# A change to a kernel

A Trainium2 kernel in raw Bass for eight cores. Each change is traced through the code before it is run; then its result is given, and at the end why.

## The inputs

From the reference program:

~~~python
D_MODEL = 1024
BATCH = 16
SEQ = 2048
DEPTH = 1
EPS = 1e-6
POOL_WINDOWS = (2, 4, 8, 16)
N_POOL_GROUPS = len(POOL_WINDOWS)
POOL_WIDTH = D_MODEL // 2
POOL_GC = POOL_WIDTH // N_POOL_GROUPS
HEAD_DIM = 64
N_Q_HEADS = (D_MODEL // 2) // HEAD_DIM
N_KV_HEADS = 2
GROUP = N_Q_HEADS // N_KV_HEADS
ATTN_WIDTH = N_Q_HEADS * HEAD_DIM
KV_WIDTH = N_KV_HEADS * HEAD_DIM
WINDOW = 128
BLOCK = 128
NEG_INF = -1e30
ROPE_THETA = 500000.0
ROT_DIM = HEAD_DIM // 4
N_BRANCHES = 2
GATE_WIDTH = N_BRANCHES * D_MODEL
IN_SPLITS = (POOL_WIDTH, POOL_WIDTH + ATTN_WIDTH, POOL_WIDTH + ATTN_WIDTH + KV_WIDTH,
             POOL_WIDTH + ATTN_WIDTH + 2 * KV_WIDTH)
IN_WIDTH = POOL_WIDTH + ATTN_WIDTH + 2 * KV_WIDTH + GATE_WIDTH
D_FF = 4 * D_MODEL
def setup_inputs(seed: int = 0) -> dict:
    key = jax.random.key(seed)
    ks = jax.random.split(key, 16)
    nrm = jax.random.normal
    f32 = jnp.float32
    def gain(k):
        return 1.0 + 0.1 * nrm(k, (DEPTH, D_MODEL), f32)
    return {
        "x": nrm(ks[0], (BATCH, SEQ, D_MODEL), f32),
        "g_mix_pre": gain(ks[1]),
        "w_in": nrm(ks[2], (DEPTH, D_MODEL, IN_WIDTH), f32) * D_MODEL ** -0.5,
        "b_in": 0.02 * nrm(ks[3], (DEPTH, IN_WIDTH), f32),
        "w_pool": nrm(ks[4], (DEPTH, N_POOL_GROUPS, POOL_GC, POOL_GC), f32) * POOL_GC ** -0.5,
        "pool_scale": 1.0 + 0.1 * nrm(ks[5], (DEPTH, POOL_WIDTH), f32),
        "attn_sinks": 0.5 * nrm(ks[6], (DEPTH, N_Q_HEADS), f32),
        "w_branch_pool": nrm(ks[7], (DEPTH, POOL_WIDTH, D_MODEL), f32) * POOL_WIDTH ** -0.5,
        "w_branch_attn": nrm(ks[8], (DEPTH, ATTN_WIDTH, D_MODEL), f32) * ATTN_WIDTH ** -0.5,
        "w_out": nrm(ks[9], (DEPTH, D_MODEL, D_MODEL), f32) * D_MODEL ** -0.5,
        "g_mix_post": gain(ks[10]),
        "g_mlp_pre": gain(ks[11]),
        "w_up": nrm(ks[12], (DEPTH, D_MODEL, D_FF), f32) * D_MODEL ** -0.5,
        "w_down": nrm(ks[13], (DEPTH, D_FF, D_MODEL), f32) * D_FF ** -0.5,
        "g_mlp_post": gain(ks[14]),
    }
~~~

## The kernel

This version passes the check below. Parts that the changes do not touch are left out, as marked.

~~~python
import contextlib
import numpy as np
import concourse.bass as bass
import concourse.mybir as mybir
from concourse.bass_utils import run_bass_kernel_spmd
F32 = mybir.dt.float32
BF16 = mybir.dt.bfloat16
I32 = mybir.dt.int32
AF = mybir.ActivationFunctionType
ALU = mybir.AluOpType
AX = mybir.AxisListType
NCORES = 8
# ... lines 13 to 16 left out
T = 512
NT = TOK_PER_CORE // T
LAST = NT - 1
EPS = 1e-6
ROPE_THETA = 500000.0
MAGIC = 12582912.0
# ... lines 23 to 30 stand in the diff
        self.known = known
        self.seen = {}
        self.value = {}
        self.sem = {}
    def inc(self, sem, *key, by=1):
        self.value[sem] = self.value.get(sem, 0) + by
        self.seen[(sem,) + key] = (sem, self.value[sem])
        return self.sem[sem], by
    def same(self, sem, *key, as_):
        self.seen[(sem,) + key] = self.seen[as_]
    def ge(self, sem, *key):
        name, value = self.known[(sem,) + key] if self.known is not None else ("c_dve", 1)
        return self.sem[name], value
def build_once(known):
    nc = bass.Bass("TRN2", target_bir_lowering=False, dynamic_dma_scratch_size=4096)
    es = contextlib.ExitStack()
    ev = Events(known)
    inc, same, ge = ev.inc, ev.same, ev.ge
# ... lines 49 to 52 left out
    w_u = din("w_u", [128, 8, 512])
    w_mix = din("w_mix", [8, 128, 3072])
    w_pool = din("w_pool", [128, 4, 128])
    w_out = din("w_out", [128, 8, 1024])
    w_up = din("w_up", [32, 128, 1024])
    w_down = din("w_down", [32, 128, 1024])
# ... lines 59 to 69 left out
    s_wup = scratch("s_wup", [32, 128, 1024], BF16)
    s_wdn = scratch("s_wdn", [32, 128, 1024], BF16)
# ... lines 72 to 83 left out
    def sb(name, shape, dt):
        t = at(name, shape, dt, place[0])
        place[0] = (end[0] + 31) // 32 * 32
        return t
    zone_up = place[0]
    wqkv = sb("wqkv", [128, 8, 768], BF16)
    wu = sb("wu", [128, 8, 512], BF16)
    xin = sb("xin", [128, 2, 1024], F32)
    htok = sb("htok", [128, 2, 1024], BF16)
    up = sb("up", [128, 4, 528], F32)
    ptmp = sb("ptmp", [128, 2, 528], F32)
# ... lines 95 to 101 stand in the diff
    vb = sb("vb", [128, 8, 128], BF16)
    place[0] = zone_up + 65536
    zone_mix = place[0]
    wmix = sb("wmix", [128, 8, 3072], BF16)
    zone_dn = zone_mix + 32768
    hT = sb("hT", [128, 3, 8, 512], BF16)
    wout = sb("wout", [128, 8, 1024], BF16)
# ... lines 109 to 131 left out
    maskp_i = sb("maskp_i", [128, 128], I32)
    maskc = sb("maskc", [128, 128], BF16)
    maskp = sb("maskp", [128, 128], BF16)
    wpool = sb("wpool", [128, 4, 128], BF16)
# ... lines 136 to 144 stand in the diff
    tmpc = sb("tmpc", [128, 16], F32)
    wup = at("wup", [128, 32, 8, 128], BF16, zone_up)
# ... lines 147 to 162 left out
    pa = es.enter_context(nc.psum_tensor("pa", [128, 1024], F32))
    pb = es.enter_context(nc.psum_tensor("pb", [128, 1024], F32))
    ps = es.enter_context(nc.psum_tensor("ps", [128, 2, 2, 256], F32))
    pt = es.enter_context(nc.psum_tensor("pt", [128, 512], F32))
    pv = es.enter_context(nc.psum_tensor("pv", [128, 512], F32))
    ps_bank = [ps[:, n, :, :].rearrange("p a b -> p (a b)") for n in range(2)]
    bank = [pa[:, 0:512], pa[:, 512:1024], pb[:, 0:512], pb[:, 512:1024], ps_bank[0], ps_bank[1], pt[:], pv[:]]
    def bank16(h):
        return bank[h].bitcast(BF16).rearrange("p (j n) -> p j n", j=8)
    pt16 = bank16(6)
    ps_alt = pa[:, :].rearrange("p (k g n) -> p k g n", k=2, g=2)
    tmpn = gt[:].rearrange("p a b n -> p a (b n)")
    diffs = (diff_even, diff_odd)
    wpoolf = gt[:, 0, 0, :].rearrange("p (g c) -> p g c", g=4)
# ... lines 177 to 183 stand in the diff
        ev.sem[name] = es.enter_context(nc.semaphore("d_" + name))
    PRE, POST, MLP, FF = range(4)
# ... lines 186 to 198 stand in the diff
        r0 = n * T + b * 128
        return slice(r0, r0 + 128)
    def x_buffer(n, b):
        return xres[:, b % 2, :] if n < 2 and b >= 2 else xin[:, b % 2, :]
    def x_loaded(n, b):
# ... lines 204 to 212 stand in the diff
        return 0 if t < LAST - 1 or (b + LAST - t) % 2 == 0 else 2
    def sync_program(sp):
        def const(out, in_, sem, key=""):
            with nc.allow_non_contiguous_dma(reason="small constant load"):
                sp.dma_start(out=out, in_=in_).then_inc(*inc(sem, key, by=16))
        def load_x(n, b):
            if n == 1 or n == 2 and b < 2:
                sp.wait_ge(*ge("h", n - 1, b))
            elif n >= 2:
                sp.wait_ge(*ge("h", *divmod(n * 4 + b - 2, 4)))
            sp.dma_start(out=x_buffer(n, b), in_=x_d[rows(n, b), :]).then_inc(*inc(x_loaded(n, b), n, b, by=16))
# ... lines 224 to 230 stand in the diff
            if n >= 3 and b == 0:
                sp.wait_ge(*ge("ga_mm", n - 3, 7))
            s = n % 3
            sp.dma_start_transpose(out=hT[:, s, :, b * 128:(b + 1) * 128], in_=h_d[rows(n, b), :]).then_inc(
                *inc("ht%d" % (s * 4 + b), n, b, by=16))
        def load_res(t, b):
            if t > 0 or b >= 2:
                before = divmod(t * 4 + b - 2, 4)
                sp.wait_ge(*ge("xs%d" % (b % 2), *before))
                sp.wait_ge(*ge("h2", *before))
            else:
                sp.wait_ge(*ge("h", 1, 2 + b))
            sp.dma_start(out=xres[:, b % 2, :], in_=x_d[rows(t, b), :]).then_inc(*inc("rl%d" % (b % 2), t, b, by=16))
        def store_x1(t, b):
            sp.wait_ge(*ge("x1", t, b))
            sp.dma_start(out=x1_d[rows(t, b), :], in_=xres[:, b % 2, :]).then_inc(*inc("xs%d" % (b % 2), t, b, by=16))
        def store_h2(t, b):
# ... lines 248 to 258 stand in the diff
            for b in range(4):
                sp.wait_ge(*ge("hs%d" % (b % 2), t, b))
                sp.dma_start_transpose(out=h2T[:, t % 2, :, b * 128:(b + 1) * 128], in_=h2_d[rows(t, b), :]).then_inc(
                    *inc("h2t%d" % ((t % 2) * 4 + b), t, by=16))
        load_x(0, 0)
        const(gpre[:], g_mix_pre.partition_broadcast(128), "c_gpre")
        for b in range(1, 4):
            load_x(0, b)
# ... lines 267 to 269 left out
        const(wpoolf, w_pool, "c_small", "wpool")
# ... lines 271 to 283 stand in the diff
            if t == LAST - 1:
# ... lines 285 to 287 left out
            if t == LAST:
                sp.wait_ge(*ge("pv_mm", LAST, 7))
                sp.wait_ge(*ge("diff", LAST, 3))
# ... lines 291 to 295 left out
            if t >= 1:
# ... lines 297 to 302 stand in the diff
            if t >= 1:
                store_h2(t - 1, 3)
                load_res(t, 1)
            if t == LAST:
                sp.wait_ge(*ge("ba_mm", LAST, 7))
# ... lines 308 to 318 stand in the diff
                if 0 <= t < LAST and b >= 2:
                    store_h2(t, b - 2)
                if t >= 0 and b >= 2:
                    load_res(t, b)
# ... lines 323 to 327 left out
        sp.wait_ge(*ge("mixn", LAST, 3))
        sp.dma_start(out=gpost2[:], in_=g_mlp_post.partition_broadcast(128)).then_inc(*inc("gpost2", by=16))
# ... lines 330 to 344 left out
        for t in range(NT):
# ... lines 346 to 349 left out
            for b in range(4):
                n = t * 4 + b
                sp.wait_ge(*ge("y", t, b))
                sp.dma_start(out=y_d[rows(t, b), :], in_=xb[:, n % 3, :]).then_inc(*inc("ys%d" % (n % 3), n, by=16))
# ... lines 354 to 357 left out
    def tensor_program(pe):
# ... lines 359 to 362 left out
            freed_by[h] = released
# ... lines 364 to 370 stand in the diff
                lhsT = hT[:, n % 3, k, b * 128:(b + 1) * 128]
                pe.matmul(pb[:, 0:512], lhsT=lhsT, rhs=wqkv[:, k, 0:512], start=k == 0, stop=k == 7)
# ... lines 373 to 379 stand in the diff
                m = pe.transpose(bank16(h)[:, k, :], htok[:, b % 2, k * 128:(k + 1) * 128], ident[:])
            m.then_inc(*inc("h_tr", n, b))
        def qk_transposes(n, b):
            take(6, "qkev", n, b, 1)
            pe.wait_ge(*ge("rope", n, b, 3))
            pe.wait_ge(*ge("qkvp", n, b, 2))
            for g in range(5):
                m = pe.transpose(pt16[:, g, :], qkb[:, b % 2, g * 128:(g + 1) * 128], ident[:])
            m.then_inc(*inc("qk_tr", n, b))
        def pool_in(n, c):
# ... lines 390 to 396 stand in the diff
                m = pe.matmul(bank[in_bank(n, c)], lhsT=wu[:, k, c * 128:(c + 1) * 128], rhs=hT[:, n % 3, k, :], start=k == 0, stop=k == 7)
            m.then_inc(*inc("u_mm", n, c))
        def fuse(fo):
            take(0, "fused", fo)
            if fo == 0:
                pe.wait_ge(*ge("c_dve", "wpool"))
            for g in range(4):
                m = pe.matmul(bank[0][:, g * 128:(g + 1) * 128], lhsT=wpool[:, g, :],
                              rhs=wmix[:, fo, 2048 + g * 128:2048 + (g + 1) * 128], start=True, stop=True)
            m.then_inc(*inc("fuse_mm", fo))
        def scores(a, hs):
            tb, h = divmod(hs, 2)
            gb = block(a, hs)
# ... lines 410 to 426 stand in the diff
        def prob_transposes(a, hs):
            take(6, "ptm", a, hs, 1)
            pe.wait_ge(*ge("pn", a, hs))
            for j in range(4):
                m = pe.transpose(pt16[:, j, :], pn[:, j, :], ident[:])
            m.then_inc(*inc("pt_mm", a, hs))
        def values(a, hs):
            h = hs % 2
            gb = block(a, hs)
            take(7, "yat", a, hs)
            pe.wait_ge(*ge("ptm", a, hs, 1))
            parts = ([(ptp, (gb - 1) % 8)] if gb > 0 else []) + [(ptc, gb % 8)]
            for n, (probs, ks) in enumerate(parts):
                for kv in range(2):
                    r0 = kv * 64
# ... lines 442 to 446 left out
        def gate(t, fo, i):
# ... lines 448 to 451 left out
            for k in range(8):
                c0 = (k * 2 + i) * 128
                m = pe.matmul(bank[2 + i], lhsT=wmix[:, fo, c0:c0 + 128], rhs=hT[:, t % 3, k, :], start=k == 0, stop=k == 7)
            m.then_inc(*inc(name + "_mm", t, fo))
        def branch(t, fo, i):
# ... lines 457 to 464 left out
            for c in range(4):
                c0 = 2048 + (i * 4 + c) * 128
# ... lines 467 to 483 left out
        pe.wait_ge(*ge("c_dve", "ident"))
# ... lines 485 to 490 left out
        for t in range(-1, NT):
            a, n = t + 1, t + 2
            for fo in range(8):
# ... lines 494 to 499 left out
                elif fo == 0:
# ... lines 501 to 506 stand in the diff
                if a < NT and fo > 0:
                    prob_transposes(a, fo - 1)
                if t >= 0:
                    gate(t, fo, 1)
                    branch(t, fo, 0)
# ... lines 512 to 519 stand in the diff
                if a < NT and b == 0:
                    prob_transposes(a, 7)
                if n < NT:
                    if t >= 0 and b > 0:
                        qk_transposes(n, b - 1)
# ... lines 525 to 530 left out
        for t in range(NT):
# ... lines 532 to 542 left out
            for b in range(4):
# ... lines 544 to 547 left out
                for j in range(32):
                    if b == 0:
                        pe.wait_ge(*ge("act", t, j))
                    if t == 0 and b == 0 and j % 4 == 0:
                        pe.wait_ge(*ge("wl%d" % (8 + j // 4)))
# ... lines 553 to 556 left out
    def scalar_program(sc):
        def pre_square(n, b):
# ... lines 559 to 570 stand in the diff
                sc.wait_ge(*ge("diff", n - 1, c))
                sc.wait_ge(*ge("halo", n - 1))
            sc.activation(out=up[:, c, 16:528], in_=bank[in_bank(n, c)], func=AF.Identity, bias=bug[:, c:c + 1]).then_inc(*inc("u", n, c))
        def qk_evict(n, b):
            gb = (n % 4) * 4 + b
            sc.wait_ge(*ge("qk_tr", n, b))
# ... lines 577 to 583 stand in the diff
            if fo >= 2:
                sc.wait_ge(*ge("merged", t, fo - 2))
            elif t > 0:
                sc.wait_ge(*ge("x1", t - 1, 2 + fo))
            sc.activation(out=gt[:, fo % 2, i, :], in_=bank[2 + i], func=AF.Tanh, scale=0.5,
                          bias=bug[:, 4 + i * 8 + fo:5 + i * 8 + fo]).then_inc(*inc(name, t, fo))
        def exps(a, hs):
            sc.wait_ge(*ge("nm", a, hs))
# ... lines 592 to 601 stand in the diff
            if a >= 2 and hs == 0:
                sc.wait_ge(*ge("ba_mm", a - 2, 7))
            sc.copy(out=yattn[:, a % 2, 2 * h:2 * h + 2, tb * 128:(tb + 1) * 128],
                    in_=pv[:, h * 256:(h + 1) * 256].rearrange("p (g q) -> p g q", g=2)).then_inc(*inc("yat", a, hs))
        def fuse(fo):
            sc.wait_ge(*ge("fuse_mm", fo))
            sc.copy(out=wmix[:, fo, 2048:2560], in_=bank[0]).then_inc(*inc("fused", fo))
        def post_square(t, b):
            sc.wait_ge(*ge("wo_mm", t, b))
            if b >= 2:
                sc.wait_ge(*ge("x1", t, b - 2))
            two = pa if wo_pair(t, b) == 0 else pb
            sc.activation(out=tmpn[:, b % 2, :], in_=two[:, :], func=AF.Square, scale=1.0 / 32.0,
                          accum_out=stat(POST, t, b, 0)).then_inc(*inc("postsq", t, b))
        def x1_square(t, b):
            sc.wait_ge(*ge("x1", t, b))
            if t > 0 or b >= 2:
                sc.wait_ge(*ge("hs%d" % (b % 2), *divmod(t * 4 + b - 2, 4)))
            sc.activation(out=h2b[:, b % 2, :], in_=xres[:, b % 2, :], func=AF.Square, scale=1.0 / 32.0,
                          accum_out=stat(MLP, t, b, 0)).then_inc(*inc("x1sq", t, b))
        for name, tab in (("sint", sint), ("cost", cost)):
            sc.wait_ge(*ge("c_dve", name))
            sc.activation(out=tab[:], in_=angt, func=AF.Sin).then_inc(*inc("c_act", name))
        for b in range(4):
            pre_square(0, b)
            if b > 0:
                copy_hT(0, b - 1)
        copy_hT(0, 3)
# ... lines 630 to 637 stand in the diff
                if fo == 0 and t > 0:
# ... lines 639 to 650 stand in the diff
                    fuse(fo)
# ... lines 652 to 654 left out
                    gate(t, fo, 1)
# ... lines 656 to 664 stand in the diff
                if 0 <= t < LAST and b > 0:
                    post_square(t, b - 1)
# ... lines 667 to 673 stand in the diff
                    values(a, 7)
                if 0 <= t < LAST and b > 0:
                    x1_square(t, b - 1)
        for t in range(NT):
            for j in range(32):
# ... lines 679 to 687 left out
                sc.activation(out=rl[:, (t * 32 + j) % 3, :], in_=bank[4 + j % 4], func=AF.Relu).then_inc(*inc("relu", t, j))
            for b in range(4):
# ... lines 690 to 695 left out
                sc.activation(out=tmp2[:, b % 2, :], in_=two[:, :], func=AF.Square, scale=1.0 / 32.0,
                              accum_out=stat(FF, t, b, 0)).then_inc(*inc("ffsq", t, b))
    def vector_program(ve):
        step = [0]
        def after(m):
            step[0] += 1
            m.then_inc(*inc("c_dve", step[0]))
            ve.wait_ge(*ge("c_dve", step[0]))
            return ("c_dve", step[0])
        def norm(n, b):
            ve.wait_ge(*ge("rs", PRE, n, b))
            if n == 0 and b == 0:
                ve.wait_ge(*ge("c_gpre", ""))
            ve.scalar_tensor_tensor(out=htok[:, b % 2, :], in0=x_buffer(n, b), scalar=stat(PRE, n, b, 2), in1=gpre[:],
                                    op0=ALU.mult, op1=ALU.mult).then_inc(*inc("h", n, b))
        def qkv(n, b):
            gb = (n % 4) * 4 + b
# ... lines 713 to 717 left out
            ve.tensor_tensor(out=vb[:, gb % 8, :], in0=pb[:, 640:768], in1=bqkv[:, 640:768], op=ALU.add).then_inc(*inc("qkvp", n, b, 0))
            if n > 0 or b >= 2:
                before = divmod(n * 4 + b - 2, 4)
                ve.wait_ge(*ge("rope", *before, 3))
                ve.wait_ge(*ge("qk_tr", *before))
            heads = pb[:, 0:640].rearrange("p (h d) -> p h d", h=10)
            bias = bqkv[:, 0:640].rearrange("p (h d) -> p h d", h=10)
            ve.tensor_tensor(out=qkrot[:, b % 2, :, :], in0=heads[:, :, 0:16], in1=bias[:, :, 0:16],
                             op=ALU.add).then_inc(*inc("qkvp", n, b, 1))
# ... lines 727 to 747 stand in the diff
                ve.wait_ge(*ge("pv_mm", *divmod(a * 8 + hs - 1, 8)))
            ve.tensor_tensor(out=ptp[:], in0=pt16[:, 0:4, :], in1=maskp[:].unsqueeze(1).broadcast_to([128, 4, 128]),
                             op=ALU.mult).then_inc(*inc("ptm", a, hs, 0))
            ve.tensor_tensor(out=ptc[:], in0=pt16[:, 0:4, :], in1=maskc[:].unsqueeze(1).broadcast_to([128, 4, 128]),
# ... lines 752 to 761 stand in the diff
                ve.wait_ge(*ge(mm, t, fo))
                g = gt[:, fo % 2, i, :]
                ve.scalar_tensor_tensor(out=g, in0=g, scalar=1.0, in1=bank[i], op0=ALU.add, op1=ALU.mult).then_inc(*inc("t12", t, fo, i))
        def post_gain(t, b):
            two = pa if wo_pair(t, b) == 0 else pb
            ve.wait_ge(*ge("postsq", t, b))
            if t == 0 and b == 0:
                ve.wait_ge(*ge("c_gains", ""))
            ve.tensor_tensor(out=tmpn[:, b % 2, :], in0=two[:, :], in1=gpost[:], op=ALU.mult).then_inc(*inc("mixn", t, b))
        def residual(t, b):
            ve.wait_ge(*ge("rs", POST, t, b))
            ve.wait_ge(*ge("mixn", t, b))
            ve.wait_ge(*ge("rl%d" % (b % 2), t, b))
            ve.scalar_tensor_tensor(out=xres[:, b % 2, :], in0=tmpn[:, b % 2, :], scalar=stat(POST, t, b, 2), in1=xres[:, b % 2, :],
                                    op0=ALU.mult, op1=ALU.add).then_inc(*inc("x1", t, b))
# ... lines 777 to 780 left out
        def pool_diff(a, gi):
            w = 2 ** (gi + 1)
            cur = ptmp[:, WIN_LAST[gi], :]
            ve.wait_ge(*ge("win", a, gi, gi))
            diffT = diffs[a % 2]
            if a > 1:
                ve.wait_ge(*ge("bp_mm", a - 2, 7))
            m = ve.scalar_tensor_tensor(out=diffT[:, gi, :], in0=cur[:, 16:528], scalar=1.0 / w, in1=up[:, gi, 16:528],
                                        op0=ALU.mult, op1=ALU.subtract)
            if a % 4 != 0:
                m.then_inc(*inc("diff", a, gi))
                return
            m.then_inc(*inc("win_d", a, gi, 0))
            ve.tensor_tensor(out=tmpc[:, 0:15], in0=cur[:, 16:31], in1=invc[:, gi, 0:15], op=ALU.mult).then_inc(*inc("win_d", a, gi, 1))
            ve.wait_ge(*ge("win_d", a, gi, 1))
            ve.tensor_tensor(out=diffT[:, gi, 0:15], in0=tmpc[:, 0:15], in1=up[:, gi, 16:31], op=ALU.subtract).then_inc(*inc("diff", a, gi))
            ve.wait_ge(*ge("diff", a, gi))
        after(ve.memset(negs[:], NEG))
        ve.wait_ge(*ge("c_pool", "ident"))
        same("c_dve", "ident", as_=after(ve.tensor_copy(out=ident[:], in_=identf)))
        ve.wait_ge(*ge("c_pool", "pos"))
        after(ve.tensor_copy(out=posf, in_=posi))
# ... lines 803 to 805 left out
        c1 = 6.28125
# ... lines 807 to 815 left out
            same("c_dve", name, as_=after(ve.tensor_scalar(out=angt, in0=angt, scalar1=3.1415925, scalar2=-3.1415925,
                                                           op0=ALU.min, op1=ALU.max)))
        for b in range(4):
            norm(0, b)
        ve.wait_ge(*ge("c_pool", "mask"))
        after(ve.tensor_copy(out=maskp_i[:], in_=maskf[:, 0, :]))
        after(ve.tensor_copy(out=maskp[:], in_=maskf[:, 1, :]))
        after(ve.tensor_scalar(out=maskc[:], in0=maskp[:], scalar1=-1.0, scalar2=1.0, op0=ALU.mult, op1=ALU.add))
        after(ve.tensor_scalar(out=nsin[:], in0=sint[:], scalar1=-1.0, scalar2=None, op0=ALU.mult))
        ve.wait_ge(*ge("c_pool", "inv"))
        for gi in range(4):
            after(ve.tensor_copy(out=invc[:, gi, :], in_=invi))
        for gi in range(4):
            after(ve.tensor_scalar(out=invc[:, gi, :], in0=invc[:, gi, :], scalar1=float(2 ** (gi + 1)), scalar2=None, op0=ALU.min))
        after(ve.reciprocal(out=invc[:], in_=invc[:]))
# ... lines 831 to 842 stand in the diff
                if t >= 0 and fo > 0:
                    merge(t, fo - 1)
                if a < NT:
# ... lines 846 to 873 stand in the diff
                if n < NT and t >= 0:
# ... lines 875 to 881 left out
        for t in range(NT):
            for j in range(32):
# ... lines 884 to 888 left out
                ve.wait_ge(*ge("relu", t, j))
# ... lines 890 to 892 left out
                ve.tensor_tensor(out=act[:, j, :], in0=r, in1=r, op=ALU.mult).then_inc(*inc("act", t, j))
            for b in range(4):
# ... lines 895 to 898 left out
                ve.scalar_tensor_tensor(out=tmp2[:, b % 2, :], in0=two[:, :], scalar=stat(FF, t, b, 2), in1=gpost2[:],
                                        op0=ALU.mult, op1=ALU.mult).then_inc(*inc("ffn", t, b))
# ... lines 901 to 908 stand in the diff
            po.tensor_scalar(out=stat(kind, t, b, 1), in0=stat(kind, t, b, 0), scalar1=eps, scalar2=None,
                             op0=ALU.add).then_inc(*inc("rs", kind, t, b, "sum"))
            po.wait_ge(*ge("rs", kind, t, b, "sum"))
            po.tensor_tensor(out=stat(kind, t, b, 2), in0=stat(kind, t, b, 1), in1=mhalf[:], op=ALU.pow).then_inc(*inc("rs", kind, t, b))
        def rope(n, b):
            gb = (n % 4) * 4 + b
            q = b % 2
            rot, ra, rb = qkrot[:, q, :, :], ropea[:, q, :, :], ropeb[:, q, :, :]
            po.wait_ge(*ge("qkvp", n, b, 1))
            po.tensor_tensor(out=ra.rearrange("p h (two d) -> p (h two) d", two=2), in0=rot.rearrange("p h (two d) -> p (h two) d", two=2),
                             in1=cost[:, gb, :].unsqueeze(1).broadcast_to([128, 20, 8]), op=ALU.mult).then_inc(*inc("rope", n, b, 0))
            po.tensor_tensor(out=rb[:, :, 0:8], in0=rot[:, :, 8:16], in1=nsin[:, gb, :].unsqueeze(1).broadcast_to([128, 10, 8]),
                             op=ALU.mult).then_inc(*inc("rope", n, b, 1))
            po.tensor_tensor(out=rb[:, :, 8:16], in0=rot[:, :, 0:8], in1=sint[:, gb, :].unsqueeze(1).broadcast_to([128, 10, 8]),
                             op=ALU.mult).then_inc(*inc("rope", n, b, 2))
# ... lines 924 to 928 left out
        def window(a, gi, st):
            src = up[:, gi, :] if st == 0 else ptmp[:, (WIN_FIRST[gi] + st - 1) % 2, :]
            dst = ptmp[:, (WIN_FIRST[gi] + st) % 2, :]
            sh = 2 ** st
            lo = 2 * sh - 1
            if st == 0:
                po.wait_ge(*ge("u", a, gi))
                if gi == 0:
                    po.wait_ge(*(ge("halo", a - 1) if a > 0 else ge("halo", "zero")))
                    if a > 0:
                        po.wait_ge(*ge("diff", a - 1, 3))
            else:
                po.wait_ge(*ge("win", a, gi, st - 1))
            if gi > 0 and st <= 1:
                po.wait_ge(*ge("diff", a, gi - 1))
            po.tensor_tensor(out=dst[:, lo:528], in0=src[:, lo:528], in1=src[:, lo - sh:528 - sh], op=ALU.add).then_inc(
                *inc("win", a, gi, st))
        def halo(a):
            for gi in range(4):
                po.wait_ge(*ge("diff", a, gi))
# ... lines 949 to 952 left out
        def prob_norm(a, hs):
# ... lines 954 to 971 stand in the diff
        po.wait_ge(*ge("c_pool", "onem"))
        po.affine_select(out=identf, in_=identf, pattern=[[-1, 128]], compare_op=ALU.is_equal, fill=0.0, base=0,
                         channel_multiplier=1).then_inc(*inc("c_pool", "ident"))
        po.affine_select(out=maskf[:, 0, :], in_=maskf[:, 0, :], pattern=[[1, 128]], compare_op=ALU.is_gt, fill=0.0, base=0,
                         channel_multiplier=-1).then_inc(*inc("c_pool", "mask0"))
        po.affine_select(out=maskf[:, 1, :], in_=maskf[:, 1, :], pattern=[[-1, 128]], compare_op=ALU.is_gt, fill=0.0, base=0,
                         channel_multiplier=1).then_inc(*inc("c_pool", "mask"))
        po.iota(posi, pattern=[[128, 16]], base=0, channel_multiplier=1).then_inc(*inc("c_pool", "pos"))
        po.iota(invi, pattern=[[1, 16]], base=1, channel_multiplier=0).then_inc(*inc("c_pool", "inv"))
# ... lines 981 to 999 stand in the diff
                if fo == 0 and t > 0:
# ... lines 1001 to 1017 stand in the diff
                merge(t, 7)
            if a < LAST:
                halo(a)
            for b in range(4):
                if t >= 0 and b > 0:
# ... lines 1023 to 1029 stand in the diff
        root(POST, LAST, 3, "postsq", 4.0 * EPS)
        root(MLP, LAST, 3, "x1sq", EPS)
        for t in range(NT):
            for b in range(4):
                root(FF, t, b, "ffsq", EPS)
                po.wait_ge(*ge("ffn", t, b))
                n = t * 4 + b
                po.wait_ge(*ge("xb%d" % (n % 3), t, b))
                po.tensor_tensor(out=xb[:, n % 3, :], in0=xb[:, n % 3, :], in1=tmp2[:, b % 2, :], op=ALU.add).then_inc(*inc("y", t, b))
# ... lines 1039 to 1088 left out
~~~

## The check

Each version is built for the chip and then run in the instruction-level simulator with its race detector on. The run must end, and the outputs must be finite and agree with the reference within bounds. A version can fail by a data race, a semaphore race, a deadlock, NaN or inf, wrong values, a read of memory that it has not written, or a refusal by the build. The simulator fills memory that was never written with NaN and refuses most reads of bytes that still belong to an earlier tile. The race detector takes semaphore waits and drains, with what follows from them, as order. Queue order serves between TensorE's matmuls and transposes, except in the row-tile case below; on another engine it does not order a compute instruction's write after an earlier compute instruction's read, whatever the distance. It also counts as data races, when nothing orders them, two engines on one PSUM bank and 32-partition quadrant, reads included; two matmuls from different row tiles of one tiling mode into one bank and quadrant; and two Pool instructions in which different Q7 cores both read or both write the same 16 partitions, the cores being counted from each operand's start partition. A wait on an engine's compute instruction covers its earlier compute instructions. Most reads of SBUF or PSUM bytes last written under another tensor's name are refused, padding included.

## Change 1, to the kernel above

~~~diff
--- before.py
+++ after.py
@@ -23,8 +23,8 @@
 NEG = -1e30
 ENGINE_EVENTS = (
     "qkv_mm", "u_mm", "gp_mm", "ga_mm", "bp_mm", "ba_mm", "s_mm", "pt_mm", "pv_mm", "qk_tr", "fuse_mm", "wo_mm", "up_mm", "dn_mm", "h_tr",
-    "presq", "hTc", "u", "qkev", "gp", "ga", "ex", "es", "yat", "fused", "postsq", "x1sq", "relu", "ffsq", "c_act",
-    "h", "qkvp", "cp", "mx", "nm", "nms", "ptm", "den", "rec", "t12", "mixn", "x1", "h2", "diff", "win_d", "act", "ffn", "c_dve",
+    "presq", "hTc", "u", "qkev", "gp", "ga", "ex", "yat", "fused", "postsq", "x1sq", "relu", "ffsq", "c_act",
+    "h", "qkvp", "cp", "sk", "mx", "nm", "ptm", "rec", "t12", "mixn", "x1", "h2", "diff", "win_d", "act", "ffn", "c_dve",
     "rs", "win", "halo", "pn", "merged", "rope", "y", "c_pool")
 class Events:
     def __init__(self, known):
@@ -95,7 +95,7 @@
     diff_even = sb("diff_even", [128, 4, 512], BF16)
     qT = sb("qT", [128, 4, 4, 128], BF16)
     kT = sb("kT", [128, 16 * 128], BF16)
-    prob = sb("prob", [128, 4, 128], F32)
+    prob = sb("prob", [128, 4, 132], F32)
     pn = sb("pn", [128, 4, 128], BF16)
     ptc = sb("ptc", [128, 4, 128], BF16)
     ptp = sb("ptp", [128, 4, 128], BF16)
@@ -136,9 +136,8 @@
     bug = sb("bug", [128, 20], F32)
     pscale = sb("pscale", [128, 4], F32)
     sink8 = sb("sink8", [128, 8], F32)
-    nsink8 = sb("nsink8", [128, 8], F32)
     stats = sb("stats", [128, 128], F32)
-    att = sb("att", [128, 2, 7, 4], F32)
+    att = sb("att", [128, 2, 4, 4], F32)
     invc = sb("invc", [128, 4, 16], F32)
     negs = sb("negs", [128, 1], F32)
     mhalf = sb("mhalf", [128, 1], F32)
@@ -177,7 +176,7 @@
     for name in ENGINE_EVENTS:
         ev.sem[name] = es.enter_context(nc.semaphore(name))
     dma_events = ["c_gpre", "c_qkv", "c_small", "c_gains", "w_qkv", "w_u", "w_out", "gpost2"]
-    dma_events += ["w_mix%d" % f for f in range(8)] + ["cast%d" % c for c in range(16)] + ["wl%d" % c for c in range(16)]
+    dma_events += ["w_mix%d" % f for f in range(8)] + ["cast%d" % c for c in range(32)] + ["wl%d" % c for c in range(16)]
     dma_events += ["xl0", "xl1", "xl2", "xl3", "hst0", "hst1", "rl0", "rl1", "xs0", "xs1", "hs0", "hs1", "xb0", "xb1", "xb2", "ys0", "ys1", "ys2"]
     dma_events += ["ht%d" % n for n in range(12)] + ["h2t%d" % n for n in range(8)]
     for name in dma_events:
@@ -186,13 +185,11 @@
     def stat(kind, t, b, n):
         c = ((kind * 2 + t % 2) * 4 + b) * 4 + n
         return stats[:, c:c + 1]
-    MX, NM, NMS, SUM, ES, DEN, REC = range(7)
+    MX, NM, SUM, REC = range(4)
     def small(hs, n):
         return att[:, hs % 2, n, :]
     def of_half(t8, h):
         return t8.rearrange("p (kv h g) -> p h kv g", kv=2, h=2)[:, h, :, :]
-    def four(ap):
-        return ap.rearrange("p (kv g) -> p kv g", kv=2)
     def block(a, hs):
         return (a % 4) * 4 + hs // 2
     def rows(n, b):
@@ -204,9 +201,14 @@
         return "xl%d" % (b if n < 2 else b % 2)
     def score_bank(a, hs):
         return 0 if a == 0 and hs % 2 == 1 else 4
-    def score_parts(a, hs):
-        s = ps_alt if score_bank(a, hs) == 0 else ps
-        return [s[:, :, :, c:c + 128].rearrange("p a b n -> p (a b) n") for c in (0, 128)]
+    def scores_of(a, hs):
+        return ps_alt if score_bank(a, hs) == 0 else ps
+    def score_part(a, hs, c0, c1):
+        return scores_of(a, hs)[:, :, :, c0:c1].rearrange("p a b n -> p (a b) n")
+    def key_columns(gb):
+        return slice((15 - gb) * 128, (16 - gb) * 128)
+    def h_bank(n, b):
+        return 4 + b if n == 0 else 2
     def in_bank(n, c):
         return c % 2 if n == 0 else 4 + c % 2
     def wo_pair(t, b):
@@ -224,7 +226,7 @@
         def norm_out(n, b):
             sp.wait_ge(*ge("h", n, b))
             sp.dma_start(out=h_d[rows(n, b), :], in_=htok[:, b % 2, :]).then_inc(*inc("hst%d" % (b % 2), n, b, by=16))
-            if n > 1 and n * 4 + b + 2 < NT * 4:
+            if n * 4 + b + 2 < NT * 4:
                 load_x(*divmod(n * 4 + b + 2, 4))
         def norm_back(n, b):
             sp.wait_ge(*ge("hst%d" % (b % 2), n, b))
@@ -248,11 +250,13 @@
             sp.wait_ge(*ge("h2", t, b))
             sp.dma_start(out=h2_d[rows(t, b), :], in_=h2b[:, b % 2, :]).then_inc(*inc("hs%d" % (b % 2), t, b, by=16))
         def load_up(c):
-            sp.wait_ge(*ge("cast%d" % c))
+            for half in range(2):
+                sp.wait_ge(*ge("cast%d" % (2 * c + half)))
             sp.dma_start(out=wup[:, 4 * c:4 * c + 4, :, :].rearrange("p j k n -> p j (k n)"),
                          in_=s_wup[4 * c:4 * c + 4].rearrange("j p n -> p j n")).then_inc(*inc("wl%d" % c, by=16))
         def load_dn(c):
-            sp.wait_ge(*ge("cast%d" % (8 + c)))
+            for half in range(2):
+                sp.wait_ge(*ge("cast%d" % (16 + 2 * c + half)))
             sp.dma_start(out=wdn[:, 4 * c:4 * c + 4, :],
                          in_=s_wdn[4 * c:4 * c + 4].rearrange("j p n -> p j n")).then_inc(*inc("wl%d" % (8 + c), by=16))
         def load_h2T(t):
@@ -271,13 +275,10 @@
         const(sink8[:], attn_sinks.partition_broadcast(128), "c_small")
         for b in range(4):
             load_x(1, b)
-        for b in range(4):
-            norm_out(1, b)
-            if b < 2:
-                load_x(2, b)
-            else:
-                load_res(0, b - 2)
-            norm_back(1, b)
+        for b in range(2):
+            load_x(2, b)
+        for b in range(2):
+            load_res(0, b)
         const(gpost[:], g_mix_post.partition_broadcast(128), "c_gains", "post")
         const(gpre2[:], g_mlp_pre.partition_broadcast(128), "c_gains")
         for t in range(-1, NT):
@@ -297,6 +298,10 @@
                 store_x1(t - 1, 3)
                 store_h2(t - 1, 2)
                 load_res(t, 0)
+            if t == 0:
+                for b in range(3):
+                    norm_out(2, b)
+                    norm_back(2, b)
             if 0 <= t and t + 2 < NT:
                 norm_out(t + 2, 3)
                 norm_back(t + 2, 3)
@@ -308,11 +313,11 @@
                 for c in range(5):
                     load_dn(c)
             for b in range(1, 4):
-                if t + 3 < NT:
+                if 0 <= t and t + 3 < NT:
                     norm_out(t + 3, b - 1)
                 if t >= 0:
                     store_x1(t, b - 1)
-                if t + 3 < NT:
+                if 0 <= t and t + 3 < NT:
                     norm_back(t + 3, b - 1)
                 if t == LAST:
                     store_h2(t, b - 1)
@@ -364,7 +369,7 @@
         def qkv(n, b):
             take(2, "qkvp", n, b, 2)
             take(3, "qkvp", n, b, 2)
-            pe.wait_ge(*(ge("hTc", n, b) if n == 0 else ge("ht%d" % (n % 3 * 4 + b), n, b)))
+            pe.wait_ge(*(ge("hTc", n, b) if n < 2 else ge("ht%d" % (n % 3 * 4 + b), n, b)))
             if n == 0 and b == 0:
                 pe.wait_ge(*ge("w_qkv"))
             for k in range(8):
@@ -373,7 +378,7 @@
                 m = pe.matmul(pb[:, 512:768], lhsT=lhsT, rhs=wqkv[:, k, 512:768], start=k == 0, stop=k == 7)
             m.then_inc(*inc("qkv_mm", n, b))
         def h_transposes(n, b):
-            h = 4 + b
+            h = h_bank(n, b)
             take(h, "hTc", n, b)
             pe.wait_ge(*ge("h", n, b))
             for k in range(8):
@@ -390,7 +395,7 @@
             take(in_bank(n, c), "u", n, c)
             if c == 0:
                 for b in range(1, 4):
-                    pe.wait_ge(*(ge("hTc", n, b) if n == 0 else ge("ht%d" % (n % 3 * 4 + b), n, b)))
+                    pe.wait_ge(*(ge("hTc", n, b) if n < 2 else ge("ht%d" % (n % 3 * 4 + b), n, b)))
                 if n == 0:
                     pe.wait_ge(*ge("w_u"))
             for k in range(8):
@@ -410,17 +415,17 @@
             f = score_bank(a, hs)
             take(f, "ex", a, hs, 3)
             take(f + 1, "ex", a, hs, 3)
-            s = ps_alt if f == 0 else ps
+            s = scores_of(a, hs)
             pe.wait_ge(*ge("qkev", a, tb, 1))
             for g2 in range(2):
                 for kv in range(2):
                     r0 = kv * 64
                     lhsT = qT[r0:r0 + 64, tb, 2 * h + g2, :]
                     if gb > 0:
-                        m = pe.matmul(s[:, kv, g2, :], lhsT=lhsT, rhs=kT[r0:r0 + 64, (gb - 1) * 128:(gb + 1) * 128],
+                        m = pe.matmul(s[:, kv, g2, :], lhsT=lhsT, rhs=kT[r0:r0 + 64, (15 - gb) * 128:(17 - gb) * 128],
                                       start=True, stop=True, tile_position=(r0, 0))
                     else:
-                        m = pe.matmul(s[:, kv, g2, 128:256], lhsT=lhsT, rhs=kT[r0:r0 + 64, 0:128],
+                        m = pe.matmul(s[:, kv, g2, 0:128], lhsT=lhsT, rhs=kT[r0:r0 + 64, key_columns(0)],
                                       start=True, stop=True, tile_position=(r0, 0))
                     if g2 == 1:
                         m.then_inc(*inc("s_mm", a, hs, kv))
@@ -501,6 +506,8 @@
                     for c in range(4):
                         pool_in(0, c)
                 if t < 0 and fo % 2 == 0:
+                    h_transposes(1, fo // 2)
+                elif t < 0:
                     qkv(1, fo // 2)
                 if a < NT and fo == 0:
                     qk_transposes(a, 3)
@@ -512,8 +519,8 @@
                     branch(t, fo, 1)
                 if a < NT and fo > 0:
                     values(a, fo - 1)
-                if t < 0 and fo in (1, 3, 5):
-                    qk_transposes(1, fo // 2)
+                if t < 0 and fo in (2, 4, 6):
+                    qk_transposes(1, fo // 2 - 1)
             for b in range(4):
                 if n < NT and t >= 0:
                     qkv(n, b)
@@ -559,12 +566,12 @@
             sc.wait_ge(*ge(x_loaded(n, b), n, b))
             if n > 0 or b >= 2:
                 before = divmod(n * 4 + b - 2, 4)
-                sc.wait_ge(*(ge("h_tr", *before) if before[0] < 1 else ge("hst%d" % (b % 2), *before)))
+                sc.wait_ge(*(ge("h_tr", *before) if before[0] < 2 else ge("hst%d" % (b % 2), *before)))
             sc.activation(out=htok[:, b % 2, :], in_=x_buffer(n, b), func=AF.Square, scale=1.0 / 32.0,
                           accum_out=stat(PRE, n, b, 0)).then_inc(*inc("presq", n, b))
         def copy_hT(n, b):
             sc.wait_ge(*ge("h_tr", n, b))
-            sc.copy(out=hT[:, n, :, b * 128:(b + 1) * 128], in_=bank16(4 + b)).then_inc(*inc("hTc", n, b))
+            sc.copy(out=hT[:, n, :, b * 128:(b + 1) * 128], in_=bank16(h_bank(n, b))).then_inc(*inc("hTc", n, b))
         def pool_in(n, c):
             sc.wait_ge(*ge("u_mm", n, c))
             if n > 0:
@@ -577,7 +584,7 @@
             if n > 0:
                 sc.wait_ge(*ge("s_mm", n - 1, 2 * b + 1, 1))
             sc.copy(out=qT[:, b, :, :], in_=pt16[:, 0:4, :]).then_inc(*inc("qkev", n, b, 0))
-            sc.copy(out=kT[:, gb * 128:(gb + 1) * 128], in_=pt16[:, 4, :]).then_inc(*inc("qkev", n, b, 1))
+            sc.copy(out=kT[:, key_columns(gb)], in_=pt16[:, 4, :]).then_inc(*inc("qkev", n, b, 1))
         def gate(t, fo, i):
             name = ("gp", "ga")[i]
             sc.wait_ge(*ge(name + "_mm", t, fo))
@@ -592,10 +599,8 @@
             if a > 0 or hs > 0:
                 sc.wait_ge(*ge("pn", *divmod(a * 8 + hs - 1, 8)))
             for j in range(4):
-                sc.activation(out=prob[:, j, :], in_=score_parts(a, hs)[1][:, j, :], func=AF.Exp, scale=0.125, bias=small(hs, NM)[:, j:j + 1],
-                              accum_out=small(hs, SUM)[:, j:j + 1]).then_inc(*inc("ex", a, hs, j))
-            sc.wait_ge(*ge("nms", a, hs))
-            sc.activation(out=small(hs, ES), in_=small(hs, NMS), func=AF.Exp).then_inc(*inc("es", a, hs))
+                sc.activation(out=prob[:, j, 0:129], in_=score_part(a, hs, 0, 129)[:, j, :], func=AF.Exp, scale=0.125,
+                              bias=small(hs, NM)[:, j:j + 1], accum_out=small(hs, SUM)[:, j:j + 1]).then_inc(*inc("ex", a, hs, j))
         def values(a, hs):
             tb, h = divmod(hs, 2)
             sc.wait_ge(*ge("pv_mm", a, hs))
@@ -630,8 +635,6 @@
         sc.wait_ge(*ge("c_dve", "consts"))
         for b in range(1, 4):
             qk_evict(0, b - 1)
-        pre_square(1, 0)
-        pre_square(1, 1)
         for t in range(-1, NT):
             a, n = t + 1, t + 2
             for fo in range(8):
@@ -639,12 +642,16 @@
                     post_square(t - 1, 3)
                 if fo == 1 and t > 0:
                     x1_square(t - 1, 3)
+                if t < 0 and fo in (2, 4, 6):
+                    copy_hT(1, fo // 2)
                 if a < NT and fo >= 2:
                     values(a, fo - 2)
                 if 0 < a < NT and fo == 0:
                     qk_evict(a, 3)
                 if t < 0 and fo in EARLY_NORMS:
                     pre_square(*EARLY_NORMS[fo])
+                if t == 0 and fo in SQUARES_2:
+                    pre_square(2, SQUARES_2[fo])
                 if t >= 0:
                     gate(t, fo, 0)
                 if t == 0:
@@ -656,9 +663,10 @@
                 elif fo == 0:
                     for c in range(4):
                         pool_in(0, c)
+                    copy_hT(1, 0)
                     qk_evict(0, 3)
-                elif fo in (1, 3, 5):
-                    qk_evict(1, fo // 2)
+                elif fo in (2, 4, 6):
+                    qk_evict(1, fo // 2 - 1)
             if a < NT:
                 values(a, 6)
             for b in range(4):
@@ -667,7 +675,7 @@
                 if n < NT:
                     if t >= 0 and b > 0:
                         qk_evict(n, b - 1)
-                    if t < NT - 3 and (t >= 0 or b >= 2):
+                    if 0 <= t < NT - 3:
                         pre_square(t + 3, b)
                     pool_in(n, b)
                 if a < NT and b == 0:
@@ -727,21 +735,18 @@
             ve.tensor_tensor(out=qkb[:, b % 2, :].rearrange("p (h d) -> p h d", h=10)[:, :, 16:64], in0=heads[:, :, 16:64],
                              in1=bias[:, :, 16:64], op=ALU.add).then_inc(*inc("qkvp", n, b, 2))
         def score_max(a, hs):
-            h = hs % 2
             ve.wait_ge(*ge("s_mm", a, hs, 0))
             ve.wait_ge(*ge("s_mm", a, hs, 1))
-            mask = maskp_i[:].unsqueeze(1).broadcast_to([128, 4, 128])
-            s_prev, s_cur = score_parts(a, hs)
-            data = s_prev if block(a, hs) > 0 else negs[:].unsqueeze(1).broadcast_to([128, 4, 128])
-            ve.copy_predicated(out=s_cur, mask=mask, data=data).then_inc(*inc("cp", a, hs))
+            ve.tensor_scalar(out=scores_of(a, hs)[:, :, :, 128:129].rearrange("p a b n -> p a (b n)"), in0=of_half(sink8[:], hs % 2),
+                             scalar1=8.0, scalar2=None, op0=ALU.mult).then_inc(*inc("sk", a, hs))
+            mask = maskp_i[:, 1:128].unsqueeze(1).broadcast_to([128, 4, 127])
+            data = score_part(a, hs, 129, 256) if block(a, hs) > 0 else negs[:].unsqueeze(1).broadcast_to([128, 4, 127])
+            ve.copy_predicated(out=score_part(a, hs, 1, 128), mask=mask, data=data).then_inc(*inc("cp", a, hs))
             ve.wait_ge(*ge("cp", a, hs))
-            ve.tensor_reduce(out=small(hs, MX), in_=s_cur, axis=AX.X, op=ALU.max).then_inc(*inc("mx", a, hs))
+            ve.wait_ge(*ge("sk", a, hs))
+            ve.tensor_reduce(out=small(hs, MX), in_=score_part(a, hs, 0, 129), axis=AX.X, op=ALU.max).then_inc(*inc("mx", a, hs))
             ve.wait_ge(*ge("mx", a, hs))
-            ve.scalar_tensor_tensor(out=four(small(hs, NM)), in0=four(small(hs, MX)), scalar=-0.125, in1=of_half(nsink8[:], h),
-                                    op0=ALU.mult, op1=ALU.min).then_inc(*inc("nm", a, hs))
-            ve.wait_ge(*ge("nm", a, hs))
-            ve.tensor_tensor(out=four(small(hs, NMS)), in0=four(small(hs, NM)), in1=of_half(sink8[:], h),
-                             op=ALU.add).then_inc(*inc("nms", a, hs))
+            ve.tensor_scalar(out=small(hs, NM), in0=small(hs, MX), scalar1=-0.125, scalar2=None, op0=ALU.mult).then_inc(*inc("nm", a, hs))
         def prob_parts(a, hs):
             ve.wait_ge(*ge("pt_mm", a, hs))
             if a > 0 or hs > 0:
@@ -752,10 +757,7 @@
                              op=ALU.mult).then_inc(*inc("ptm", a, hs, 1))
         def denominators(a, hs):
             ve.wait_ge(*ge("ex", a, hs, 3))
-            ve.wait_ge(*ge("es", a, hs))
-            ve.tensor_tensor(out=small(hs, DEN), in0=small(hs, SUM), in1=small(hs, ES), op=ALU.add).then_inc(*inc("den", a, hs))
-            ve.wait_ge(*ge("den", a, hs))
-            ve.reciprocal(out=small(hs, REC), in_=small(hs, DEN)).then_inc(*inc("rec", a, hs))
+            ve.reciprocal(out=small(hs, REC), in_=small(hs, SUM)).then_inc(*inc("rec", a, hs))
         def merge(t, fo):
             for i, (gate, mm) in enumerate((("gp", "bp_mm"), ("ga", "ba_mm"))):
                 ve.wait_ge(*ge(gate, t, fo))
@@ -831,12 +833,9 @@
         ve.wait_ge(*ge("c_small", ""))
         same("c_dve", "wpool", as_=after(ve.tensor_tensor(out=wpool[:], in0=wpoolf, in1=pscale[:].unsqueeze(2).broadcast_to([128, 4, 128]),
                                                           op=ALU.mult)))
-        after(ve.tensor_scalar(out=nsink8[:], in0=sink8[:], scalar1=-1.0, scalar2=None, op0=ALU.mult))
         same("c_dve", "consts", as_=after(ve.tensor_scalar(out=bug[:, 4:20], in0=bug[:, 4:20], scalar1=0.5, scalar2=None, op0=ALU.mult)))
         for b in range(4):
             qkv(0, b)
-        norm(1, 0)
-        norm(1, 1)
         for t in range(-1, NT):
             a, n = t + 1, t + 2
             for fo in range(8):
@@ -846,28 +845,32 @@
                     score_max(a, fo)
                 if fo == 0 and t > 0:
                     post_gain(t - 1, 3)
-                if t < 0 and fo % 2 == 0:
+                if t < 0 and fo % 2 == QKV_1_IN:
                     qkv(1, fo // 2)
+                if t < 0 and fo in EARLY_NORMS:
+                    norm(*EARLY_NORMS[fo])
+                if t < 0 and fo in FIRST_DIFF_AT:
+                    pool_diff(a, FIRST_DIFF_AT[fo])
                 if a < NT and fo > 0:
                     prob_parts(a, fo - 1)
                 if a < NT:
                     denominators(a, fo)
                 if fo == 0 and t > 0:
                     residual(t - 1, 3)
-                if a < NT and fo in DIFF_AT:
+                if 0 < a < NT and fo in DIFF_AT:
                     pool_diff(a, DIFF_AT[fo])
-                if t < 0 and fo in EARLY_NORMS:
-                    norm(*EARLY_NORMS[fo])
                 if fo == 2 and t > 0:
                     mlp_norm(t - 1, 2)
-                if fo == 4 and 0 <= t and t + 2 < NT:
+                if t == 0 and fo in NORMS_2:
+                    norm(2, NORMS_2[fo])
+                if fo == 4 and 0 < t and t + 2 < NT:
                     norm(t + 2, 3)
                 if fo == 5 and t > 0:
                     mlp_norm(t - 1, 3)
             if t >= 0:
                 merge(t, 7)
             for b in range(4):
-                if t < NT - 3 and (t >= 0 and b >= 1 or b == 3):
+                if 0 <= t < NT - 3 and b >= 1:
                     norm(t + 3, b - 1)
                 if 0 <= t < LAST and b > 0:
                     post_gain(t, b - 1)
@@ -901,8 +904,12 @@
     WIN_FIRST = (0, 1, 1, 0)
     WIN_LAST = (0, 0, 1, 1)
     WIN_AT = {0: ((0, 0),), 1: ((1, 0), (1, 1)), 2: ((2, 0), (2, 1)), 3: ((2, 2),), 4: ((3, 0), (3, 1)), 5: ((3, 2),), 6: ((3, 3),)}
-    EARLY_NORMS = {0: (1, 2), 2: (1, 3), 5: (2, 0), 7: (2, 1)}
+    EARLY_NORMS = {0: (1, 0), 1: (1, 1), 3: (1, 2), 5: (1, 3)}
     DIFF_AT = {0: 0, 1: 1, 3: 2, 6: 3}
+    QKV_1_IN = 1
+    FIRST_DIFF_AT = {1: 0, 2: 1, 4: 2, 7: 3}
+    SQUARES_2 = {0: 0, 1: 1, 3: 2, 4: 3}
+    NORMS_2 = {1: 0, 2: 1, 4: 2, 5: 3}
     def pool_program(po):
         def root(kind, t, b, sq, eps):
             po.wait_ge(*ge(sq, t, b))
@@ -954,18 +961,21 @@
             po.wait_ge(*ge("rec", a, hs))
             if a > 0 or hs > 0:
                 po.wait_ge(*ge("pt_mm", *divmod(a * 8 + hs - 1, 8)))
-            po.tensor_tensor(out=pn[:], in0=prob[:], in1=small(hs, REC).unsqueeze(2).broadcast_to([128, 4, 128]),
+            po.tensor_tensor(out=pn[:], in0=prob[:, :, 0:128], in1=small(hs, REC).unsqueeze(2).broadcast_to([128, 4, 128]),
                              op=ALU.mult).then_inc(*inc("pn", a, hs))
         def merge(t, fo):
             po.wait_ge(*ge("t12", t, fo, 1))
             if t > 0 and fo == 0:
                 po.wait_ge(*ge("wo_mm", t - 1, 3))
             po.tensor_tensor(out=merged[:, fo, :], in0=gt[:, fo % 2, 0, :], in1=gt[:, fo % 2, 1, :], op=ALU.add).then_inc(*inc("merged", t, fo))
+        def cast_mix(f):
+            po.dma_start(out=wmix[:, f, :], in_=w_mix[f]).then_inc(*inc("w_mix%d" % f, by=16))
         def cast_mlp(c):
-            src, dst = (w_up, s_wup) if c < 8 else (w_down, s_wdn)
-            c0 = (c % 8) * 4
-            po.dma_start(out=dst[c0:c0 + 4], in_=src[c0:c0 + 4]).then_inc(*inc("cast%d" % c, by=16))
+            src, dst = (w_up, s_wup) if c < 16 else (w_down, s_wdn)
+            c0 = (c % 16) * 2
+            po.dma_start(out=dst[c0:c0 + 2], in_=src[c0:c0 + 2]).then_inc(*inc("cast%d" % c, by=16))
         po.dma_start(out=wqkv[:], in_=w_qkv).then_inc(*inc("w_qkv", by=16))
+        po.dma_start(out=wu[:], in_=w_u).then_inc(*inc("w_u", by=16))
         po.memset(mhalf[:], -0.5).then_inc(*inc("c_pool", "mhalf"))
         po.memset(identf, 1.0).then_inc(*inc("c_pool", "one"))
         po.memset(maskf, 1.0).then_inc(*inc("c_pool", "onem"))
@@ -981,19 +991,10 @@
         po.memset(up[:, :, 0:16], 0.0).then_inc(*inc("halo", "zero"))
         for b in range(4):
             root(PRE, 0, b, "presq", EPS)
-            if b == 2:
-                po.dma_start(out=wu[:], in_=w_u).then_inc(*inc("w_u", by=16))
-        for f in range(4):
-            po.dma_start(out=wmix[:, f, :], in_=w_mix[f]).then_inc(*inc("w_mix%d" % f, by=16))
-        for f in range(4, 8):
-            po.dma_start(out=wmix[:, f, :], in_=w_mix[f]).then_inc(*inc("w_mix%d" % f, by=16))
-        po.dma_start(out=wout[:], in_=w_out).then_inc(*inc("w_out", by=16))
         po.wait_ge(*ge("c_dve", "consts"))
         po.wait_ge(*ge("c_act", "cost"))
         for b in range(4):
             rope(0, b)
-        root(PRE, 1, 0, "presq", EPS)
-        root(PRE, 1, 1, "presq", EPS)
         for t in range(-1, NT):
             a, n = t + 1, t + 2
             for fo in range(8):
@@ -1001,17 +1002,28 @@
                     root(POST, t - 1, 3, "postsq", 4.0 * EPS)
                 if t >= 0 and fo > 0:
                     merge(t, fo - 1)
-                if a < NT:
+                if 0 < a < NT:
                     for gi, st in WIN_AT.get(fo, ()):
                         window(a, gi, st)
                 if t < 0 and fo in EARLY_NORMS:
                     root(PRE, *EARLY_NORMS[fo], "presq", EPS)
-                if t < 0 and fo % 2 == 0:
+                if t == 0 and fo in SQUARES_2:
+                    root(PRE, 2, SQUARES_2[fo], "presq", EPS)
+                if t < 0 and fo % 2 == QKV_1_IN:
                     rope(1, fo // 2)
                 if a < NT:
                     prob_norm(a, fo)
-                if 0 <= t < 4 and 2 <= fo < 6:
-                    cast_mlp(4 * t + fo - 2)
+                if t < 0:
+                    for gi, st in WIN_AT.get(fo, ()):
+                        window(a, gi, st)
+                if t < 0 and fo % 2 == 0:
+                    cast_mix(fo // 2)
+                if t == 0 and fo < 4:
+                    cast_mix(4 + fo)
+                if t == 0 and fo == 5:
+                    po.dma_start(out=wout[:], in_=w_out).then_inc(*inc("w_out", by=16))
+                if 1 <= t and 1 <= fo < 7 and 6 * (t - 1) + fo - 1 < 32:
+                    cast_mlp(6 * (t - 1) + fo - 1)
                 if fo == 1 and t > 0:
                     root(MLP, t - 1, 3, "x1sq", EPS)
             if t >= 0:
@@ -1023,7 +1035,7 @@
                     root(POST, t, b - 1, "postsq", 4.0 * EPS)
                 if n < NT and t >= 0:
                     rope(n, b)
-                if t < NT - 3 and (t >= 0 or b >= 2):
+                if 0 <= t < NT - 3:
                     root(PRE, t + 3, b, "presq", EPS)
                 if t >= 0 and b > 0:
                     root(MLP, t, b - 1, "x1sq", EPS)
~~~

### Trace

1. Hunks in order.
- Events: `es`, `nms`, `den` go; `sk` comes.
- `prob` grows to 132 columns; `nsink8` goes; `att` keeps 4 kinds.
- `cast%d` runs to 32 semaphores; `load_up` and `load_dn` wait on two each.
- `scores_of`, `score_part`, `key_columns`, `h_bank` are new; kT blocks are stored in reverse order.
- Tile n=1 takes its transposed h through PE bank 2 and an ACT copy, no longer through `h_d`.
- SP: `norm_out(1,b)` goes; x(2,0), x(2,1) and two `load_res` stand alone; `norm_out(2,b)` moves to t=0.
- Scores: sink in PSUM column 128, mask over columns 1..127, exp over 129 columns.
- DVE, ACT and Pool: work on n=1 is spread over t=-1, on n=2 over t=0. Pool DMAs (`wu`, `wmix`, `wout`, casts) move.

2. Is column 128 free for the sink? For gb>0 the rhs is `(15 - gb) * 128:(17 - gb) * 128`: block gb comes first, then gb-1, so columns 0..127 are current keys and 128..255 previous keys. The previous-key mask comes from `pattern=[[1, 128]], compare_op=ALU.is_gt`, multiplier -1, so previous key j counts only for j>i. Key 0 never counts: column 128 is spare, and column 0 always keeps its current key. The predicated copy moves 129..255 onto 1..127 with `maskp_i[:, 1:128]`, aligned j to j.

3. Are the values right? Column 128 holds 8·sink; the maximum covers 0:129; NM = -0.125·max; the exp with scale 0.125 gives exp(sink-m) there, and `accum_out` adds it. SUM is thus the former DEN. `prob_norm` reads 0:128. Heads: `of_half` yields [128,2,2] as kv,g; `scores_of` is kv,g,n; qT uses `2 * h + g2`. They agree.

4. First block, gb=0: the matmul writes `s[:, kv, g2, 0:128]` from `key_columns(0)` = 1920:2048, where `qk_evict` puts block 0. Columns 129..255 hold nothing of this block, and `data` is `negs`, so nothing reads them. Column 128 is written by `sk` before the reduce. For gb=1 the range is 1792:2048, inside kT; gb=15 gives 0:256. Each block was evicted before its `qkev` wait.

5. Operand rules. The new `tensor_scalar` writes fp32 into PSUM from SBUF, legal for VectorE. `copy_predicated` has one PSUM data input and an SBUF mask. The view `"p a b n -> p a (b n)"` merges a size-1 n; element order is plain. Whether the builder merges those unequal steps is not printed; nothing shows a refusal.

6. Order around `sk`. Both `s_mm` waits precede it. `sk` and `cp` touch disjoint columns (128 against 1..127 written and 129.. read). The reduce waits on both. The next scores in these banks `take` them on `ex(a,hs,3)`, which follows `nm`, hence `mx`. MX at hs overwrites what NM of hs-2 read: the `s_mm(hs)` wait follows an `ex` that follows that `nm`. SUM at hs: ACT waits on `pn(hs-1)`, which follows `rec(hs-1)` and so `rec(hs-2)`. REC is covered likewise. The removed `es` and `den` waits leave no reader behind in the printed code.

7. Space in the first zone: wqkv 12288, wu 8192, xin 8192, htok 4096, up 8448, ptmp 4224, diff_even 4096, qT 4096, kT 4096, prob 2112, pn, ptc and ptp 3072, vb 2048: 64960 of 65536 bytes. It fits. Semaphores: 54 engine and 102 DMA make 156, below the 256 on the core, of which some are reserved.

8. Bank 2 at t=-1. `h_transposes(1,0)` takes bank 2 after `qkvp(0,3,2)`; `qkv(1,0)` at fo=1 takes it after `hTc(1,0)`; `h_transposes(1,1)` at fo=2 after `qkvp(1,0,2)`. The pairs repeat to fo=6 and 7. No PE write meets a DVE or ACT read there. `bank16(2)` is 1024 bf16 columns in 2 KiB; unit step, even runs, as a PE transpose needs.

9. Deadlock, fo=0? ACT does `pre_square(1,0)` (needs `h_tr(0,2)`), the pool copies, then `copy_hT(1,0)`. Pool does the root, DVE `norm(1,0)` after `score_max(0,0)`, PE the transposes. PE `pool_in(0,2)` needs `u(0,0)`, which no later PE work gates. Open chains: none.

10. fo=1: Pool does `root(1,1)` before `rope(1,0)`; DVE does `qkv(1,0)` before `norm(1,1)`; PE `qkv(1,0)` needs `hTc(1,0)`, finished in fo=0. `pool_diff(0,0)` needs the window issued at Pool fo=0. Pool `window(1,0)` needs `diff(0,0)`, which DVE issues before `denominators(0,1)`; Pool stands in `prob_norm(0,1)` meanwhile, and `rec` arrives.

11. fo=2 and a middle trip. ACT `copy_hT(1,1)` needs `h_transposes(1,1)`, which PE issues after `scores(0,2)` (bank 4 free by `ex(0,0,3)`). `values(0,1)` needs `yat(0,0)`, next on ACT. `qk_transposes(1,0)` needs `rope(1,0,3)` from fo=1; ACT's `qk_evict(1,0)` ends fo=2, before `prob_transposes(0,2)` wants bank 6. Its qT write waits on `s_mm(0,1,1)`. At fo=4 and 6 the wanted `s_mm` are hs 3 and 5, already issued. `diff(0,3)` at fo=7 follows `win(0,3,3)` at fo=6, and `halo(0)` follows it.

12. SP: it blocks on `h(1,3)` (fo=5) in `load_res(0,1)`. What behind it is needed sooner? The gains, first read by `post_gain(0,0)` at t=0. `load_x(1,b)` is ahead, and `c_small` too, so `sink8` is there: DVE waits on `c_small` before its loop.

13. x and htok for n=2: `load_x(2,0)` waits on `h(1,0)`, the prior user of `xin[:,0]`. `pre_square(2,0)` waits on `h_tr(1,2)`; `pre_square(2,2)` on `hst0(2,0)`, which SP issues after DVE fo=1, ACT being at fo=3. `norm_out(2,0)` also loads x(2,2), then (2,3), (3,0), (3,1): every later tile is loaded once. `norm_back(2,b)` fills slot 2 before `qkv(2,b)`; `norm_back(3,0)` waits on `ga_mm(0,7)`.

14. Weights: `w_mix0..3` are issued at t=-1, `w_mix4..7` at t=0 fo 0..3, `wout` at fo=5, all ahead of the trips that use them. PE's own waits on them are left out. Casts: NT=8 (32768 tokens over 8 cores, T=512); t=1 gives 0..5, t=6 gives 30 and 31, so all 32. Two rows each, and `load_dn(c)` waits on 16+2c and 17+2c.

15. `wu` is now loaded before the constants. Where `identf`, `posi` and the other scratch views lie is left out; no printed line puts them on `wu`.

16. Weighing: no fault was found. The riskiest new access is the sink write into PSUM column 128, closed by `ve.wait_ge(*ge("sk", a, hs))` behind both `s_mm` waits; next is bank 2, closed by `take(h, "hTc", n, b)`. The forecast is a pass, with the size-1 merge and the unseen overlays as remaining doubt.

Verdict before the run: it passes the check (chance of passing: 82 in 100).

### Result

The version passed the check. It also gave the right result on a Trainium2 chip.

## Why change 1 passed

A near version failed with a data race:

~~~text
RaceCondition: Single-core race (core 0)
READ(ps) without proper synchronization with prior op WRITE(ps) which is DVE instruction #75, but this READ is only synchronized with DVE instructions through #73.
Prior Instruction I-12902 : DVE TensorScalarPtr out=[dt.float32@ps_set+128:[[1024, 128], [256, 4]]] in=[dt.float32@sink8_84_set:[[8, 128], [4, 2], [1, 2]], 8] op0=AluOpType.mult reverse0=False op1=AluOpType.bypass reverse1=False apply_transpose=False is_tensor_scalar_addr=False is_scalar_tensor_tensor=False is_tensor_tensor_scan=False negate_second_output=False  update:S[sk]++1
[cut]
~~~

From that version to this one:

~~~diff
--- before.py
+++ after.py
@@ -740,7 +740,7 @@
             ve.tensor_scalar(out=scores_of(a, hs)[:, :, :, 128:129].rearrange("p a b n -> p a (b n)"), in0=of_half(sink8[:], hs % 2),
                              scalar1=8.0, scalar2=None, op0=ALU.mult).then_inc(*inc("sk", a, hs))
-            mask = maskp_i[:].unsqueeze(1).broadcast_to([128, 4, 128])
-            data = score_part(a, hs, 128, 256) if block(a, hs) > 0 else negs[:].unsqueeze(1).broadcast_to([128, 4, 128])
-            ve.copy_predicated(out=score_part(a, hs, 0, 128), mask=mask, data=data).then_inc(*inc("cp", a, hs))
+            mask = maskp_i[:, 1:128].unsqueeze(1).broadcast_to([128, 4, 127])
+            data = score_part(a, hs, 129, 256) if block(a, hs) > 0 else negs[:].unsqueeze(1).broadcast_to([128, 4, 127])
+            ve.copy_predicated(out=score_part(a, hs, 1, 128), mask=mask, data=data).then_inc(*inc("cp", a, hs))
             ve.wait_ge(*ge("cp", a, hs))
             ve.wait_ge(*ge("sk", a, hs))
~~~

The place where this change breaks most easily is the sink slot. The `sk` instruction writes PSUM column 128 and `copy_predicated` follows it on the same engine. Between the two stands no wait on `sk`; the wait comes only before `tensor_reduce`.

The passing code needs none there, because `data = score_part(a, hs, 129, 256)` starts one column past the sink and the output covers columns 1 to 127. `sk` and `cp` then share no byte. The values stay right: the previous-key mask holds only where key index exceeds query index, so previous key 0 never counts.

The near version read `score_part(a, hs, 128, 256)`. Its message names the writer: `TensorScalarPtr` at `ps_set+128`, step 256, count 4, which is column 128 of the four heads, updating `sk`. The reader is cut off, but the lines that differ belong to `copy_predicated` alone, and with them changed the race is gone; `tensor_reduce` waits on `sk` in both versions. So the read is that of `copy_predicated`.

The rule is the message's: a read ordered only through #73 is not ordered after write #75. The Trainium skill's Vector engine page agrees that same-engine order does not make a read after a write safe. By the printed mask the near version's stale element would have been unselected; no chip run of that version is shown.

The trace in hindsight. Step 6 decided it: "`sk` and `cp` touch disjoint columns (128 against 1..127 written and 129.. read)", with step 2 showing why previous key 0 may be dropped. Step 16 credits the wait on `sk`, which protects the reduce but not the copy; the copy is protected by the column bounds in step 6.

Recounts hold: 64960 of 65536 bytes, 54 + 102 = 156 semaphores, casts 30 and 31 at t=6.

The result settles step 5's doubt about the size-1 merge and step 15's about unseen overlays with `wu`. Steps 8, 9 and 11 rested partly on left-out lines: the body of `take` and where the scores and exps are issued.

To carry over. To carry over, as a rule: when a value is placed in a spare column of a PSUM tile, check the column range of every later VectorE read against it: a same-engine read that includes that column needs a wait that covers the write or an explicit drain, or its range must leave that column out.
